# A change to a kernel

A Trainium2 kernel in raw Bass. Each change is traced through the code before it is run; then its result is given, and at the end why.

## The inputs

From the reference program:

~~~python
D_MODEL = 1024
BATCH = 1
SEQ = 512
DEPTH = 2
DEC_BATCH = 8
DEC_SEQ = 8
PAST_LEN = 256
PAGE_SIZE = 128
EPS = 1e-6
DN_HEADS = 4
DN_HEAD_DIM = 128
DN_WIDTH = DN_HEADS * DN_HEAD_DIM
CONV_WIDTH = 4
DN_CHUNK = 64
SWA_GROUPS = ((128, 1), (512, 4), (2048, 16))
N_SWA_GROUPS = len(SWA_GROUPS)
SWA_HEADS = 4
SWA_HEAD_DIM = 64
SWA_WIDTH = N_SWA_GROUPS * SWA_HEADS * SWA_HEAD_DIM
SWA_OUT = SWA_HEADS * SWA_HEAD_DIM
SWA_BLOCK = 128
ROPE_THETA = 10000.0
POOL_WINDOWS = (2, 4, 8, 16)
N_POOL_GROUPS = len(POOL_WINDOWS)
POOL_GROUP = 384
POOL_WIDTH = N_POOL_GROUPS * POOL_GROUP
POOL_BUF = max(POOL_WINDOWS) - 1
N_BRANCH = 3
IN_SIZES = (3 * DN_WIDTH, DN_WIDTH, DN_HEADS, DN_HEADS, 3 * SWA_WIDTH, POOL_WIDTH, N_BRANCH * D_MODEL)
IN_COLS = sum(IN_SIZES)
PEER_KEYS = 128
PEER_EXPERTS = PEER_KEYS * PEER_KEYS
PEER_HEADS = 8
PEER_TOPK = 16
PEER_DKEY = 256
PEER_BLOCK = 128
kernel_name = "hybrid_deltanet_dilated_pool_peer_step"
~~~

The reference program's inputs, by name, type and shape:

~~~text
x_prompt: float32 [1, 512, 1024]
x_sample: float32 [8, 8, 1024]
state_delta: float32 [2, 8, 4, 128, 128]
state_conv: float32 [2, 8, 3, 1536]
cache_win0: float32 [2, 8, 128, 2, 4, 64]
cache_win1: float32 [2, 8, 256, 2, 4, 64]
cache_win2: float32 [2, 8, 256, 2, 4, 64]
state_pool: float32 [2, 8, 15, 1536]
norm_mix: float32 [2, 1024]
w_in: float32 [2, 1024, 8968]
conv_w: float32 [2, 4, 1536]
a_log: float32 [2, 4]
dt_bias: float32 [2, 4]
dn_norm: float32 [2, 128]
w_pool: float32 [2, 4, 384, 384]
pool_scale: float32 [2, 1536]
w_branch: float32 [2, 2304, 1024]
w_out: float32 [2, 1024, 1024]
norm_ffn: float32 [2, 1024]
peer_query: float32 [2, 1024, 2048]
peer_subkeys: float32 [2, 2, 128, 128]
peer_up: float32 [2, 16384, 1024]
peer_down: float32 [2, 16384, 1024]
norm_final: float32 [1024]
~~~

## The kernel

This version passes the check below. Parts that the changes do not touch are left out, as marked.

~~~python
import itertools
import math
import numpy as np
from contextlib import ExitStack
import concourse.bass as bass
from concourse import mybir
F32 = mybir.dt.float32
U32 = mybir.dt.uint32
ALU = mybir.AluOpType
ACT = mybir.ActivationFunctionType
AX = mybir.AxisListType
D = 1024
DEPTH = 2
SEQ, NB, NT = 512, 8, 8
PAST = 256
EPS = 1e-6
H, HD = 4, 128
QKV = 3 * H * HD
CONV = 4
GROUPS = ((128, 1), (512, 4), (2048, 16))
SLOTS, SD = 4, 64
SW = len(GROUPS) * SLOTS * SD
POOLS = (2, 4, 8, 16)
PG = 384
PW = len(POOLS) * PG
PBUF = max(POOLS) - 1
C_Z, C_AB, C_B = QKV, QKV + 512, QKV + 512 + 2 * H
C_U = C_B + 3 * SW
C_G = C_U + PW
IN_COLS = C_G + 3 * D
KEYS, PH, TOPK = 128, 8, 16
EXPERTS = KEYS * KEYS
NQ = PH * 2
P = 128
TILES = 5
KT = D // P
NS = NB * NT
TOK = SEQ + NS
HALF = TOK // 2
# ... lines 40 to 75 left out
    for _, dil in GROUPS[1:]:
# ... lines 77 to 81 left out
    for _, dil in GROUPS[1:]:
        seg.append((PAST + t - np.arange(PAST)[None]) % dil == 0)
    k = np.arange(32)[None]
    for _, dil in GROUPS:
# ... lines 86 to 102 left out
class Semaphores:
    def __init__(self, make, keep, mixing, experts):
        self.loaded = make("loaded")
        self.loaded2 = make("loaded2")
# ... lines 107 to 111 left out
        self.stored = mixing("stored")
# ... lines 113 to 115 left out
        self.pe_b = make("pe_b")
# ... lines 117 to 124 left out
        self.dve_a = make("dve_a")
        self.dve_b = make("dve_b")
        self.dve_c = make("dve_c")
        self.dve_d = make("dve_d")
        self.dve_e = make("dve_e")
        self.pool_a = make("pool_a")
        self.filled = make("filled")
# ... lines 132 to 135 left out
        self.rooted = make("rooted")
# ... lines 137 to 142 stand in the diff
        self.next_mean = experts("next_mean")
        self.next_rooted = experts("next_rooted")
        self.next_rows = experts("next_rows")
        self.next_turned = experts("next_turned")
        self.next_hT_a = experts("next_hT_a")
        self.next_hT_b = experts("next_hT_b")
# ... lines 149 to 155 left out
        self.x_copied = experts("x_copied")
# ... lines 157 to 160 left out
        self.scored = experts("scored")
        self.far_scored = self.act_c
        self.far_sums = self.pe_c
# ... lines 164 to 173 left out
        self.scored0 = experts("scored0")
# ... lines 175 to 201 left out
        self.gate_weights = [keep(f"gate_weights{i}") for i in range(GATE_RING)]
        self.gate_sum = keep("gate_sum")
        self.gate_copied = keep("gate_copied")
        self.gate_stored = [keep(f"gate_stored{i}") for i in range(GATE_OUT)]
# ... lines 206 to 208 left out
AT_MIX, AT_LATE, AT_WORK = 0, 8192, 16384
AT_OC = AT_WORK + 16384
class Room:
    def __init__(self, nc, at, end):
        self.nc, self.at, self.end = nc, at, end
    def __call__(self, name, shape, dt=F32):
        at = self.at
        self.at += -(-4 * math.prod(shape[1:]) // 32) * 32
        assert self.at <= self.end, (name, self.at - self.end)
        return self.nc.alloc_sbuf_tensor_at(fresh(name), shape, dt, offset=at)
# ... lines 219 to 221 left out
    def __init__(self, eng, sem):
        self.eng, self.sem, self.n, self.base = eng, sem, 0, 0
# ... lines 224 to 229 left out
    shape = list(v.shape)
    shape[dim] = n
    return v.broadcast_to(shape)
def table(g, name, rows=P):
    o, n = CONST[name]
    return g.consts[0:rows, o:o + n]
def ident(g, rows=P):
    return table(g, "ident", rows)[:, 0:rows]
def layer(ap, l):
    names = " ".join(f"d{i}" for i in range(len(ap.shape) - 1))
    first = names.split(" ")[0]
    return ap[bass.ds(l, 1)].rearrange(f"a {names} -> (a {first}) {names[len(first) + 1:]}")
# ... lines 242 to 245 left out
    for first, last in g.runs[1 - g.turn]:
        pool.sem_clear(range(first, last + 1))
def clear_single(pool, runs):
    for first, last in runs:
# ... lines 250 to 253 left out
    sb = places.inner.above()
    rows = sb("rows", [P, TILES, D])
    gam, junk, ss = sb("gam", [P, D]), sb("junk", [P, D]), sb("ss", [P, 8])
# ... lines 257 to 329 left out
def project(nc, g, pe, u, weights, rhs, nk, done, free_a, free_b):
    if u >= BANKS_A:
        pe.wait_ge(free_a, u - BANKS_A + 1)
    if u >= BANKS_B:
        pe.wait_ge(free_b, 2 * (u - BANKS_B + 1))
    for k in range(nk):
        nc.tensor.matmul(part_a(g, u), weights(k), rhs(k)[:, 0:HALF], start=k == 0, stop=k == nk - 1)
        last = nc.tensor.matmul(part_b(g, u), weights(k), rhs(k)[:, HALF:TOK], start=k == 0, stop=k == nk - 1)
    last.then_inc(done, 1)
# ... lines 339 to 346 left out
def load_slabs(sp, g, ring, sources, ahead=0):
# ... lines 348 to 355 left out
def slab_ready(eng, g, i, ahead=0):
# ... lines 357 to 360 left out
def rows_of(w):
    return w.rearrange("(k p) c -> p k c", p=P)
EXT = CONV - 1 + SEQ + NB * (CONV - 1 + NT)
EXT_S = CONV - 1 + SEQ
class DeltaPlaces:
    def __init__(self, g, t, l):
        sb = g.space(AT_LATE)
        self.zT, self.cc = sb("zT", [P, 4, TOK]), sb("cc", [P, 12, TOK])
        self.vecs, self.ab = sb("vecs", [P, 64]), sb("ab", [P, TILES, 8])
# ... lines 370 to 387 stand in the diff
    sq, rn = sb("sq", [P, 4, TOK]), sb("rn", [P, NORMED, TOK])
    ones = g.ones
    samples = ext[:, :, EXT_S:EXT].rearrange("p c (b j) -> p c b j", b=NB)
    with nc.Block() as block:
# ... lines 392 to 399 left out
        def _(pe):
            for u in range(16):
# ... lines 402 to 429 left out
                if 0 <= c < NORMED:
                    pe.wait_ge(s.act_e, c + 1)
                    if c:
                        pe.wait_ge(s.dve_d, c)
                    nc.tensor.matmul(g.ps[:, 7, :], ones[:], sq[:, c % 4, 0:SEQ], start=True, stop=True)
                    nc.tensor.matmul(g.ps[:, 5, 0:NS], ones[:], sq[:, c % 4, SEQ:TOK], start=True, stop=True).then_inc(s.pe_e, 1)
        @block.gpsimd
        def _(pool):
            clear_other_set(pool, g)
# ... lines 439 to 453 stand in the diff
                    nc.scalar.copy(ext[:, u, CONV - 1:CONV - 1 + HALF], part_a(g, u)).then_inc(s.act_a, 1)
                else:
                    nc.scalar.activation(zT[:, u - 12, 0:HALF], part_a(g, u), ACT.Silu).then_inc(s.act_a, 1)
                    act.wait_ge(s.dve_a, 2 * (u + 1))
                    nc.scalar.activation(zT[:, u - 12, HALF:TOK], zT[:, u - 12, HALF:TOK], ACT.Silu).then_inc(s.link_act, 1)
# ... lines 459 to 477 left out
        def _(dve):
            link = Link(dve, s.link_dve)
            def convolve(c):
# ... lines 481 to 491 left out
                for w in range(1, CONV):
                    nc.vector.scalar_tensor_tensor(out=out_p, in0=ins_p(w), scalar=wt(w), in1=out_p, op0=ALU.mult,
                                                   op1=ALU.add).then_inc(s.link_dve, 1)
                    link.n += 1
                    last = nc.vector.scalar_tensor_tensor(out=out_s, in0=ins_s(w), scalar=wt(w), in1=out_s,
                                                          op0=ALU.mult, op1=ALU.add)
# ... lines 498 to 504 stand in the diff
                    nc.vector.tensor_copy(ext[:, u, CONV - 1 + HALF:EXT_S], part_b_prompt(g, u)).then_inc(s.dve_a, 1)
                    nc.vector.tensor_copy(samples[:, u, :, CONV - 1:], part_b_samples(g, u)).then_inc(s.dve_a, 1)
                else:
                    nc.vector.tensor_copy(zT[:, u - 12, HALF:TOK], part_b(g, u)).then_inc(s.dve_a, 2)
# ... lines 509 to 551 left out
    bank = lambda b, r, w: g.ps[0:r, b, 0:H * w].rearrange("p (h c) -> p h c", h=H)
# ... lines 553 to 788 left out
    sq, rn, junk = kbg[:, 2, 0:H * NS], kbg[:, 3, 0:H * NS], kbg[:, 3, H * NS:H * NS + HD]
# ... lines 790 to 1072 left out
    next_semaphores(g)
# ... lines 1074 to 1122 stand in the diff
    next_semaphores(g)
    places = g.space(AT_CACHES)
# ... lines 1125 to 1130 left out
WB = 384
# ... lines 1132 to 1144 left out
def window_in(nc, g, t, o, l, slab, vals, vals_s, qkT, qkT_s, gates, sb):
    s = g.s
    ring = (slab, sb("ring", [P, KT, WB]))
# ... lines 1148 to 1245 left out
def window_prompt(nc, g, o, l, vals, vals_s, qkT, gates, caches, sb):
# ... lines 1247 to 1253 left out
        out, at = [], 0
# ... lines 1255 to 1264 left out
    for u, (n, _) in enumerate(units):
# ... lines 1266 to 1275 left out
    with nc.Block() as block:
# ... lines 1277 to 1289 left out
        def _(pe):
# ... lines 1291 to 1304 left out
            def turn(u, q):
# ... lines 1306 to 1311 left out
                last.then_inc(s.pe_b, 1)
            def weigh(u):
                if u == 0:
                    gates.project(pe, 0)
                pe.wait_ge(s.dve_b, u + 1)
                turn(u, 0)
# ... lines 1318 to 1326 stand in the diff
            def values(v):
                n, h0 = units[2 * v]
                tiles = tiles_of(n)
# ... lines 1330 to 1341 left out
        def _(act):
            quad = 0
            def exps(u):
# ... lines 1345 to 1347 left out
                nc.scalar.activation(sc[:, u % 2, 0:w], sc[:, u % 2, 0:w], ACT.Exp, bias=stat[:, u % 2, 1:2], scale=SD ** -0.5,
                                     accum_out=stat[:, u % 2, 2:3]).then_inc(s.act_a, 1)
            exps(0)
            for u in range(len(units)):
# ... lines 1352 to 1357 left out
                for q in range(3):
                    m = min(4, count - 4 * q)
                    if m > 0:
                        act.wait_ge(s.pe_b, quad + 1)
                        nc.scalar.copy(pT[:, u % 2, 4 * q:4 * q + m, :], g.ps[:, shared_bank("quad", u, q), 0:m * P].rearrange("p (k c) -> p k c", k=m)
                                       ).then_inc(s.act_b, 1)
# ... lines 1364 to 1373 stand in the diff
            link = Link(dve, s.link_dve)
# ... lines 1375 to 1411 left out
class Caches:
    def __init__(self, g, t, l, sb):
        self.g, self.t, self.l = g, t, l
        self.keys, self.values = [sb("kc", [P, QUAD, 10, P]), None], sb("vc", [P, QUAD, 5, 256])
# ... lines 1416 to 1422 left out
    def ahead(self, sp):
# ... lines 1424 to 1426 left out
def window_samples(nc, g, t, l, vals_s, qkT_s, gates, caches, turned, low, high, slots):
# ... lines 1428 to 1430 left out
    pT = high("pT", [P, 2, 8, P])
# ... lines 1432 to 1445 stand in the diff
            caches.load_keys(sp, 1, s.map0)
            sp.dma_start(pool_slab(slots, 0), pool_weights(t, l, 0)).then_inc(s.pool_slab, 16)
            sp.wait_ge(s.pe_e, 2)
            caches.load_values(sp, 1, s.loaded2)
# ... lines 1450 to 1456 stand in the diff
                if u == 0:
# ... lines 1458 to 1526 left out
            gate(7)
            turn_sums(2)
# ... lines 1529 to 1540 stand in the diff
                                     accum_out=stat[:, u % 2, 2:3]).then_inc(s.act_b, 1)
# ... lines 1542 to 1566 left out
            gate(6)
            copy_sums(2)
# ... lines 1569 to 1575 stand in the diff
            link = Link(dve, s.link_dve)
            def first(u):
                bank = score_bank(u)
                dve.wait_ge(s.pe_b, u + 1)
# ... lines 1580 to 1616 left out
            for a in range(2):
                rows = slice(a * SD, (a + 1) * SD)
# ... lines 1619 to 1637 left out
UW = UP + NB * US
KEPT = PBUF + NB * PBUF
POOL_UNITS = PW // P
POOL_ORDER = list(reversed(range(POOL_UNITS)))
# ... lines 1642 to 1649 stand in the diff
    s = g.s
    sb, high = g.space(AT_WORK), g.space(AT_OC + PW // P * TOK)
    wp, ext = sb("wp", [P, 2, 3, PG]), sb("ext", [P, 2, 3, UW])
# ... lines 1653 to 1657 left out
    G = len(POOLS)
    maps_in = (s.map0, s.map1)
    group = lambda k: G - 1 - k
# ... lines 1661 to 1664 left out
    with nc.Block() as block:
        @block.sync
        def _(sp):
# ... lines 1668 to 1684 stand in the diff
            for k in range(G):
                sp.wait_ge(s.pool_a, 2 * k + 2)
                sp.dma_start(layer(o["pool"], l)[group(k)], tail[:, k]).then_inc(s.pool_stored, 16)
            sp.wait_ge(s.pool_stored, 16 * G * (l + 1))
        @block.gpsimd
# ... lines 1690 to 1697 stand in the diff
            for k in range(G):
                i = k % 2
                pool.wait_ge(s.dve_a, 6 * k + 6)
                pool.wait_ge(s.dve_b, k + 1)
# ... lines 1702 to 1817 left out
MERGE_RING = 3
# ... lines 1819 to 1825 stand in the diff
        return self.slot(j)[:, 0:18 * P].rearrange("p (k c) -> p k c", k=18)
    def gate(self, j):
# ... lines 1828 to 1834 stand in the diff
        eng.wait_ge(self.g.s.merge_in[j % MERGE_RING], 32 * (self.l * uses + j // MERGE_RING + 1))
class Output:
    ORDER = (4, 0, 1, 2, 3)
    def __init__(self, nc, g, t, l, oc, merge, rows, late):
        self.nc, self.g, self.l, self.merge, self.rows, self.late = nc, g, l, merge, rows, late
        self.src = (g.oa, g.ob, oc)
        self.w_o, self.gamma = rows_of(layer(t["w_out"], l)), t["norm_ffn"][bass.ds(l, 1)]
        sb = g.space(AT_WORK)
        self.merged, self.w_out, self.term = sb("merged", [P, KT, TOK]), sb("w_out", [P, KT, D]), sb("term", [P, TOK])
        mix = g.space(AT_MIX)
        self.gam, self.junk, self.ss = mix("gam", [P, D]), mix("junk", [P, D]), mix("ss", [P, 8])
        self.columns = [(j, b) for j in range(KT) for b in range(3)]
        self.units = len(self.columns)
# ... lines 1848 to 1934 left out
    def vector(self, dve, link, first_route):
# ... lines 1936 to 1948 left out
        for v, n in enumerate(self.ORDER):
# ... lines 1950 to 1963 left out
            if v == 0:
                dve.wait_ge(s.loaded2, 16)
            nc.vector.scalar_tensor_tensor(out=self.rows[0:r, n, :], in0=g.x[0:r, n, :], scalar=root, in1=self.gam[0:r, :],
                                           op0=ALU.mult, op1=ALU.mult).then_inc(s.normed, 1)
# ... lines 1968 to 1974 stand in the diff
            names = "abc"[:len(shape)]
            sizes = dict(zip(names, shape))
            parts.append(room[:, at:at + n].rearrange(f"p ({' '.join(names)}) -> p {' '.join(names)}", **sizes))
            at += n
        self.hT, self.ring, self.keysT = parts
class Router:
    def __init__(self, nc, g, sb, sc, sc0, ids, gates):
        self.nc, self.g, self.sc, self.sc0, self.ids, self.gates = nc, g, sc, sc0, ids, gates
        self.top, self.at = sb("top", [P, 2, TOPK]), sb("at", [P, 2, TOPK], U32)
        self.atf, self.best = sb("atf", [P, 2, TOPK]), sb("best", [P, TOPK])
        self.pos, self.two = sb("pos", [P, TOPK], U32), sb("two", [P, 2, TOPK], U32)
        self.twof, self.num, self.den = sb("twof", [P, 2, TOPK]), sb("num", [P, 2, TOPK]), sb("den", [P, 2, 2])
        self.cand, self.pick = sb("cand", [P, TOPK * TOPK]), sb("pick", [P, 2, TOPK, TOPK])
# ... lines 1988 to 2031 left out
        self.nc.scalar.activation(gt, gt, ACT.Exp, accum_out=self.den[0:r, i % 2, 0:1]).then_inc(s.gate_exp, 1)
# ... lines 2033 to 2044 left out
TOGETHER = 2
HEADS = [(n, h) for h in range(PH) for n in range(TOGETHER)] + [(n, h) for n in range(TOGETHER, TILES) for h in range(PH)]
# ... lines 2047 to 2056 stand in the diff
FIRST_ASKED, REST_ASKED = ((3, 5), (5, 6), (8, 10), (12, 13)), (0, 2)
# ... lines 2058 to 2064 stand in the diff
    if q < EXTENDED:
        return FEW[(q - BEGUN) % len(FEW)]
    return GO_ON[(q - EXTENDED) % len(GO_ON)]
PLACE = [place_of(q) for q in range(PAIRS)]
# ... lines 2069 to 2084 stand in the diff
                sp.wait_ge(s.next_rows, n + 1)
                sp.dma_start(self.o["y_p"][0, n * P:(n + 1) * P], self.rows[:, n]).then_inc(s.y_stored, 16)
            for a in range(2):
                sp.wait_ge(s.next_rows, LAST_TILE + a + 1)
                sp.dma_start(self.o["y_s"].rearrange("b t d -> (b t) d")[:, a * 512:(a + 1) * 512],
# ... lines 2090 to 2116 stand in the diff
             g.ps[:, 4 + half, :].rearrange("p (k c) -> p k c", k=4)[:, :, 0:r]).then_inc((g.s.next_hT_a, g.s.next_hT_b)[half], 1)
    def scale(self, n, columns):
        r = ROWS[n]
        self.nc.vector.scalar_tensor_tensor(out=self.rows[0:r, n, columns], in0=self.g.x[0:r, n, columns], scalar=self.ss[0:r, n:n + 1],
# ... lines 2121 to 2141 stand in the diff
            kk = 4 * half + k
            last = nc.tensor.transpose(g.ps[:, 4 + half, k * P:k * P + r], self.rows[0:r, n, kk * P:(kk + 1) * P], ident(g, r))
# ... lines 2144 to 2161 stand in the diff
        for a in range(2):
            if a:
                act.wait_ge(s.x_half, 1)
# ... lines 2165 to 2171 stand in the diff
            act.wait_ge(s.next_turned, LAST_TILE + 1)
            self.copy_half(nc.scalar.copy, LAST_TILE, 0)
    def bank(self, a):
        return 2 * (LAST_TILE % 2) + a
    def last_vector(self, dve, link):
        nc, g, s = self.nc, self.g, self.g.s
        dve.wait_ge(s.summed, TILES)
        for a in (1, 0):
            if a == 0:
                dve.wait_ge(s.square_half, 2)
            nc.vector.tensor_copy(g.x[0:NS, LAST_TILE, a * 512:(a + 1) * 512], g.ps[0:NS, self.bank(a), :]).then_inc(s.x_half, 1)
        dve.wait_ge(s.square_half, 3)
        root = self.ss[0:NS, LAST_TILE:TILES]
# ... lines 2185 to 2191 stand in the diff
        if self.hT is not None:
            dve.wait_ge(s.next_turned, LAST_TILE + 2)
# ... lines 2194 to 2222 left out
    halves = [(u + v, a) for u in range(0, NQ, 2) for a in range(2) for v in range(2)]
    columns = lambda u, a: slice(NEAR, TOK) if a else slice(P if u < 2 else 0, NEAR)
# ... lines 2225 to 2228 left out
        at = FIRST_ASKED if step == 0 else ASKED
# ... lines 2230 to 2448 left out
def build(nc, t, o):
    with ExitStack() as ctx:
        g = State()
        sb = lambda name, shape, dt=F32: ctx.enter_context(nc.sbuf_tensor(fresh(name), shape, dt))
# ... lines 2453 to 2469 left out
        (keep, _), (mixing, of_mixing), (experts, of_experts) = common(), common(), common()
# ... lines 2471 to 2484 left out
        g.before = sb("before", [P, 1])
        floor, top = nc.sbuf_base, nc.sbuf_top
        floor = -(-floor // 32) * 32
        g.space = lambda at: Room(nc, floor + 4 * at, top)
        g.ps = ctx.enter_context(nc.psum_tensor("ps", [P, 8, 512], F32))
        columns = [g.space(AT_MIX)("hT", [P, KT, TOK]) for l in range(DEPTH)] + [None]
        places = [DeltaPlaces(g, t, l) for l in range(DEPTH)] + [None]
        g.hT = columns[0]
        opening(nc, g, t, places[0])
        for l in range(DEPTH):
# ... lines 2495 to 2499 left out
            gates = window_stage(nc, g, t, o, l, slots, slab)
            oc = g.space(AT_OC)("oc", [P, PW // P, TOK])
            merge = Merge(g, t, l, slots + [g.space(AT_MIX)("slot", [P, SLOT])])
            pool_stage(nc, g, t, o, l, oc, slots, merge, gates)
            ffn = g.space(AT_OC)
# ... lines 2505 to 2517 stand in the diff
def win(i, prompt):
    rows = min(GROUPS[i][0], SEQ if prompt else PAST + NT)
    return (DEPTH, 1 if prompt else NB, rows, 2, SLOTS, SD)
OUTPUTS = [("y_p", (1, SEQ, D)), ("y_s", (NB, NT, D)), ("delta_p", (DEPTH, 1, H, HD, HD)), ("delta_s", (DEPTH, NB, H, HD, HD)),
           ("conv", (DEPTH, P, 12, 27)),
           ("win0_p", win(0, True)), ("win0_s", win(0, False)), ("win1_p", win(1, True)), ("win1_s", win(1, False)),
# ... lines 2524 to 2529 stand in the diff
    vecs = [columns_first(inputs["conv_w"]).transpose(0, 3, 1, 2).reshape(DEPTH, P, 48),
            columns_first(inputs["pool_scale"]).transpose(0, 2, 1), inputs["dn_norm"].reshape(DEPTH, P, 1)]
    keys = np.concatenate([inputs[f"cache_win{i}"][:, :, :, 0] for i in range(3)], axis=2)
    keys = keys.reshape(DEPTH, NB, 5, P, 2, P).transpose(0, 1, 5, 2, 4, 3)
    return {"conv": conv.reshape(DEPTH, P, 12, 24), "pool": pool.reshape(DEPTH, P, POOL_UNITS, NB * PBUF),
            "vecs": np.concatenate(vecs, axis=2), "keys_t": keys.reshape(DEPTH, NB, P, 10, P),
            "subkeys_t": inputs["peer_subkeys"].transpose(0, 3, 1, 2)}
# ... lines 2537 to 2543 left out
    return tuple(np.ascontiguousarray(made[name]) if name in made else r[f"out_{name}"] for name in names)
def kernel(**inputs):
    _names.clear()
    import concourse.bacc as bacc
# ... lines 2548 to 2554 stand in the diff
    arrays["in_consts"] = constants()
    t = {name[3:]: nc.dram_tensor(name, a.shape, mybir.dt.from_np(a.dtype), kind="ExternalInput").ap() for name, a in arrays.items()}
    t["gate_rows"] = nc.dram_tensor("gate_rows", (DEPTH, GATE_UNITS, P, TOK), F32, kind="Internal").ap()
# ... lines 2558 to 2561 left out
~~~

## The check

Each version is built for the chip and then run in the instruction-level simulator with its race detector on. The run must end, and the outputs must be finite and agree with the reference within bounds. A version can fail by a data race, a semaphore race, a deadlock, NaN or inf, wrong values, a read of memory that it has not written, or a refusal by the build. The simulator fills memory that was never written with NaN and refuses most reads of bytes that still belong to an earlier tile.

## Change 1, to the kernel above

~~~diff
--- before.py
+++ after.py
@@ -137,6 +137,8 @@
         self.normed = make("normed")
         self.turned = make("turned")
         self.out_done = make("out_done")
+        self.ahead_weights = [self.dve_a, self.dve_b, self.dve_c]
+        self.ahead_stored = [self.dve_d, self.dve_e]
         self.dots_done = experts("dots_done")
         self.next_gamma = experts("next_gamma")
         self.next_squared = experts("next_squared")
@@ -370,18 +372,16 @@
         self.heads, self.gb = sb("heads", [P, 8]), sb("gb", [P, TILES, 8])
         self.inner, self.chunks = sb.above(), sb.above()
         self.ring = self.inner("ring", [P, 2, 4096])
-        w_in = layer(t["w_in"], l)
-        self.slabs = [rows_of(w_in)[:, :, i * 512:(i + 1) * 512] for i in range(4)]
+        self.slabs = [layer(t["in_delta"], l)[i] for i in range(4)]
     def first_slab(self, i):
         return slab_view(self.ring, i, KT, 512), self.slabs[i]
 def delta_stage(nc, g, t, o, l, slab, places):
-    w_in = layer(t["w_in"], l)
     p = places
-    delta_in(nc, g, t, o, l, w_in, p.zT, p.cc, p.vecs, p.ab, p.heads, p.ring, p.slabs, p.inner)
+    delta_in(nc, g, t, o, l, p.zT, p.cc, p.vecs, p.ab, p.heads, p.ring, p.slabs, p.inner)
     next_semaphores(g)
     delta_chunks(nc, g, t, o, l, p.zT, p.cc, p.vecs, p.ab, p.heads, p.gb, p.chunks, slab)
 NORMED = 2 * H
-def delta_in(nc, g, t, o, l, w_in, zT, cc, vecs, ab, heads, ring, slabs, sb):
+def delta_in(nc, g, t, o, l, zT, cc, vecs, ab, heads, ring, slabs, sb):
     s = g.s
     ext, tail = sb("ext", [P, 12, EXT]), sb("tail", [P, 12, 27])
     old, parts, wab = sb("old", [P, 12, 24]), sb("parts", [P, TOK]), sb("wab", [P, KT, 32])
@@ -439,15 +439,14 @@
             clear_single(pool, g.experts_runs)
             nc.gpsimd.memset(ext[:, :, 0:CONV - 1], 0.0).then_inc(s.filled, 1)
             nc.gpsimd.memset(ab[:], 0.0).then_inc(s.filled, 1)
-            nc.gpsimd.memset(wab[:], 0.0).then_inc(s.filled, 1)
         @block.scalar
         def _(act):
             act.dma_start(vecs[:, 0:61], layer(t["vecs"], l)).then_inc(s.loaded, 16)
             act.dma_start(old[:], layer(t["conv"], l)).then_inc(s.loaded, 16)
             act.dma_start(heads[:, 0:4], t["a_log"][bass.ds(l, 1)].broadcast_to([P, 4])).then_inc(s.loaded3, 16)
             act.dma_start(heads[:, 4:8], t["dt_bias"][bass.ds(l, 1)].broadcast_to([P, 4])).then_inc(s.loaded3, 16)
-            act.wait_ge(s.filled, 3)
-            act.dma_start(wab[:, :, 0:8], rows_of(w_in)[:, :, C_AB:C_AB + 8]).then_inc(s.loaded2, 16)
+            act.wait_ge(s.filled, 2)
+            act.dma_start(wab[:], layer(t["in_ab"], l)).then_inc(s.loaded2, 16)
             for u in range(16):
                 act.wait_ge(s.pe_a, u + 1)
                 if u < 12:
@@ -498,7 +497,7 @@
                     if w < CONV - 1:
                         link(last)
                 last.then_inc(s.dve_c, 1)
-            dve.wait_ge(s.filled, 3)
+            dve.wait_ge(s.filled, 2)
             for u in range(16):
                 dve.wait_ge(s.pe_a, u + 1)
                 if u < 12:
@@ -1074,49 +1073,64 @@
 GATE_UNITS = 3 * KT
 GATE_RING = 3
 GATE_OUT = 2
+class GateRun:
+    def __init__(self, layer_of, halves, before):
+        self.layer, self.halves, self.before = layer_of, halves, before
+        self.per = len(halves)
+        self.total = self.per * GATE_UNITS
+AHEAD = 3 * P
+GATE_RUNS = (GateRun(0, (slice(0, HALF), slice(HALF, TOK)), 0), GateRun(1, (slice(0, AHEAD),), 2 * GATE_UNITS),
+             GateRun(1, (slice(AHEAD, TOK),), 3 * GATE_UNITS))
+RUN_AHEAD = 1
+RUN_OF = (0, 2)
 class Gates:
-    def __init__(self, nc, g, t, l, sb):
-        self.nc, self.g, self.l = nc, g, l
-        self.w = rows_of(layer(t["w_in"], l))
-        self.rows = layer(t["gate_rows"], l)
-        self.ring, self.out = sb("gate_ring", [P, GATE_RING, KT, P]), sb("gate_out", [P, GATE_OUT, TOK])
+    def __init__(self, nc, g, t, run, ring, out, l, weights_in, stored):
+        self.nc, self.g, self.number, self.run = nc, g, l, GATE_RUNS[run]
+        self.w, self.rows = layer(t["in_gate"], self.run.layer), layer(t["gate_rows"], self.run.layer)
+        self.ring, self.out, self.weights_in, self.stored = ring, out, weights_in, stored
+        self.columns = slice(self.run.halves[0].start, self.run.halves[-1].stop)
+    def stored_all(self, eng):
+        for i in range(GATE_OUT):
+            eng.wait_ge(self.stored[i], 16 * (self.number + 1) * (GATE_UNITS // GATE_OUT))
     def load(self, eng, i):
-        j, b = divmod(i, 3)
-        c = C_G + b * D + j * P
-        eng.dma_start(self.ring[:, i % GATE_RING], self.w[:, :, c:c + P]).then_inc(self.g.s.gate_weights[i % GATE_RING], 16)
+        eng.dma_start(self.ring[:, i % GATE_RING], self.w[i]).then_inc(self.weights_in[i % GATE_RING], 16)
     def store(self, eng, i):
-        eng.wait_ge(self.g.s.gate_copied, 2 * (self.l * GATE_UNITS + i + 1))
-        eng.dma_start(self.rows[i], self.out[:, i % GATE_OUT]).then_inc(self.g.s.gate_stored[i % GATE_OUT], 16)
+        eng.wait_ge(self.g.s.gate_copied, self.run.before + self.run.per * (i + 1))
+        width = self.columns.stop - self.columns.start
+        eng.dma_start(self.rows[i][:, self.columns], self.out[:, i % GATE_OUT, 0:width]).then_inc(self.stored[i % GATE_OUT], 16)
         if i + GATE_RING < GATE_UNITS:
             self.load(eng, i + GATE_RING)
-    def project(self, pe, v, bank=7, behind=0):
+    def project(self, pe, v, bank=7, behind=0, hT=None):
         nc, g, s = self.nc, self.g, self.g.s
-        i, at = v // 2, v % 2 * HALF
-        if v % 2 == 0:
-            pe.wait_ge(s.gate_weights[i % GATE_RING], 16 * (self.l * (GATE_UNITS // GATE_RING) + i // GATE_RING + 1))
-        if self.l or v:
-            pe.wait_ge(s.gate_copied, self.l * 2 * GATE_UNITS + v - behind)
+        hT = g.hT if hT is None else hT
+        i, c = v // self.run.per, self.run.halves[v % self.run.per]
+        if v % self.run.per == 0:
+            pe.wait_ge(self.weights_in[i % GATE_RING], 16 * (self.number * (GATE_UNITS // GATE_RING) + i // GATE_RING + 1))
+        if self.run.before + v - behind > 0:
+            pe.wait_ge(s.gate_copied, self.run.before + v - behind)
         for k in range(KT):
-            last = nc.tensor.matmul(g.ps[:, bank, 0:HALF], self.ring[:, i % GATE_RING, k, :], g.hT[:, k, at:at + HALF],
+            last = nc.tensor.matmul(g.ps[:, bank, 0:c.stop - c.start], self.ring[:, i % GATE_RING, k, :], hT[:, k, c],
                                     start=k == 0, stop=k == KT - 1)
         last.then_inc(s.gate_sum, 1)
     def copy(self, act, v, bank=7):
         g, s = self.g, self.g.s
-        i, at = v // 2, v % 2 * HALF
-        if v % 2 == 0 and (self.l or i >= GATE_OUT):
-            act.wait_ge(s.gate_stored[i % GATE_OUT], 16 * (self.l * (GATE_UNITS // GATE_OUT) + i // GATE_OUT))
-        act.wait_ge(s.gate_sum, self.l * 2 * GATE_UNITS + v + 1)
-        self.nc.scalar.copy(self.out[:, i % GATE_OUT, at:at + HALF], g.ps[:, bank, 0:HALF]).then_inc(s.gate_copied, 1)
+        i, c = v // self.run.per, self.run.halves[v % self.run.per]
+        if v % self.run.per == 0 and (self.number or i >= GATE_OUT):
+            act.wait_ge(self.stored[i % GATE_OUT], 16 * (self.number * (GATE_UNITS // GATE_OUT) + i // GATE_OUT))
+        act.wait_ge(s.gate_sum, self.run.before + v + 1)
+        at = c.start - self.columns.start
+        self.nc.scalar.copy(self.out[:, i % GATE_OUT, at:at + c.stop - c.start], g.ps[:, bank, 0:c.stop - c.start]).then_inc(s.gate_copied, 1)
 AT_VALUES, AT_SLAB = AT_LATE + 1536, AT_LATE + 4608
 AT_CACHES = AT_WORK + 10368
 AT_PROMPT = AT_WORK + 22000
 def window_slab(t, l, i):
-    return rows_of(layer(t["w_in"], l))[:, :, C_B + i * WB:C_B + (i + 1) * WB]
+    return layer(t["in_win"], l)[i]
 def window_stage(nc, g, t, o, l, slots, slab):
     late, sb = g.space(AT_LATE), g.space(AT_WORK)
     vals_s, qkT_s = late("vals_s", [P, SW]), late("qkT_s", [P, 12, NS])
     vals = g.space(AT_VALUES)("vals", [P, 4, SW])
-    gates = Gates(nc, g, t, l, sb)
+    gates = Gates(nc, g, t, RUN_OF[l], sb("gate_ring", [P, GATE_RING, KT, P]), sb("gate_out", [P, GATE_OUT, TOK]), l,
+                  g.s.gate_weights, g.s.gate_stored)
     turned = sb.above()
     qkT = sb("qkT", [P, 12, SEQ])
     window_in(nc, g, t, o, l, slab, vals, vals_s, qkT, qkT_s, gates, sb.above())
@@ -1318,9 +1332,10 @@
                 if u % 2 == 0 and u + 2 < len(units):
                     scores(u // 2 + 1)
                 if u:
-                    gates.project(pe, 2 * u)
+                    gates.project(pe, gates.run.per * u)
                 turn(u, 1)
-                gates.project(pe, 2 * u + 1)
+                if gates.run.per == 2:
+                    gates.project(pe, 2 * u + 1)
                 turn(u, 2)
                 if u % 2:
                     values(u // 2)
@@ -1364,10 +1379,10 @@
                         quad += 1
                     if q == 0:
                         if u:
-                            gates.copy(act, 2 * u)
+                            gates.copy(act, gates.run.per * u)
                         if u + 1 < len(units):
                             exps(u + 1)
-                    elif q == 1:
+                    elif q == 1 and gates.run.per == 2:
                         gates.copy(act, 2 * u + 1)
         @block.vector
         def _(dve):
@@ -1432,14 +1447,15 @@
     sc, stat = [low("sc", [P, S_WIDTH]), high("sc", [P, S_WIDTH])], low("stat", [P, 2, 4])
     sums = low("sums", [P, 2, P])
     mask = table(g, "smask")
-    first_gate = 2 * 4 * SLOTS
+    first_gate = gates.run.per * 4 * SLOTS
+    gates_left = gates.run.total - first_gate
     gate_bank = lambda i: 0 if i % 2 else 7
     score_bank = lambda u: 3 + 2 * (u % 2)
     with nc.Block() as block:
         @block.gpsimd
         def _(pool):
             clear_other_set(pool, g)
-            for i in range(first_gate // 2 - 1, GATE_UNITS - 1):
+            for i in range(4 * SLOTS - 1, GATE_UNITS - 1):
                 gates.store(pool, i)
         @block.sync
         def _(sp):
@@ -1450,7 +1466,8 @@
         @block.tensor
         def _(pe):
             def gate(i):
-                gates.project(pe, first_gate + i, gate_bank(i), 1 if i else 0)
+                if i < gates_left:
+                    gates.project(pe, first_gate + i, gate_bank(i), 1 if i else 0)
             def scores(u):
                 half, pair = S_UNITS[u]
                 bank = score_bank(u)
@@ -1529,12 +1546,13 @@
             values(3)
             gate(8)
             turn_sums(3)
-            for i in range(9, 2 * GATE_UNITS - first_gate):
+            for i in range(9, gates_left):
                 gate(i)
         @block.scalar
         def _(act):
             def gate(i):
-                gates.copy(act, first_gate + i, gate_bank(i))
+                if i < gates_left:
+                    gates.copy(act, first_gate + i, gate_bank(i))
             def exps(u):
                 act.wait_ge(s.dve_e, u + 1)
                 nc.scalar.activation(sc[u % 2][:], sc[u % 2][:], ACT.Exp, bias=stat[:, u % 2, 1:2], scale=SD ** -0.5,
@@ -1569,7 +1587,7 @@
             turned(3)
             gate(7)
             copy_sums(3)
-            for i in range(8, 2 * GATE_UNITS - first_gate):
+            for i in range(8, gates_left):
                 gate(i)
         @block.vector
         def _(dve):
@@ -1642,8 +1660,7 @@
 POOL_SLABS = POOL_UNITS // 4
 SLOT = 4096
 def pool_weights(t, l, i):
-    c = C_U + (POOL_SLABS - 1 - i) * 512
-    return rows_of(layer(t["w_in"], l))[:, :, c:c + 512]
+    return layer(t["in_pool"], l)[POOL_SLABS - 1 - i]
 def pool_slab(slots, i):
     return slots[(i + 1) % 2][:].rearrange("p (k c) -> p k c", k=KT)
 def pool_stage(nc, g, t, o, l, oc, slots, merge, gates):
@@ -1668,17 +1685,16 @@
             sp.dma_start(old[:], layer(t["pool"], l)).then_inc(s.loaded, 16)
             sp.dma_start(pool_slab(slots, 1), pool_weights(t, l, 1)).then_inc(s.slab0, 16)
             for k in range(2):
-                sp.dma_start(wp[:, k], rows_of(layer(t["w_pool"], l)[group(k)])).then_inc(maps_in[k], 16)
+                sp.dma_start(wp[:, k], layer(t["w_pool"], l)[group(k)]).then_inc(maps_in[k], 16)
             sp.wait_ge(s.slab_free, 1)
             sp.dma_start(pool_slab(slots, 2), pool_weights(t, l, 2)).then_inc(s.slab1, 16)
             sp.wait_ge(s.pe_d, 6)
-            sp.dma_start(wp[:, 0], rows_of(layer(t["w_pool"], l)[group(2)])).then_inc(maps_in[0], 16)
+            sp.dma_start(wp[:, 0], layer(t["w_pool"], l)[group(2)]).then_inc(maps_in[0], 16)
             sp.wait_ge(s.slab_free, 2)
-            for i in range(GATE_OUT):
-                sp.wait_ge(s.gate_stored[i], 16 * (l + 1) * (GATE_UNITS // GATE_OUT))
+            gates.stored_all(sp)
             merge.load(sp, 0)
             sp.wait_ge(s.pe_d, 12)
-            sp.dma_start(wp[:, 1], rows_of(layer(t["w_pool"], l)[group(3)])).then_inc(maps_in[1], 16)
+            sp.dma_start(wp[:, 1], layer(t["w_pool"], l)[group(3)]).then_inc(maps_in[1], 16)
             sp.wait_ge(s.slab_free, 3)
             merge.load(sp, 1)
             merge.load(sp, 2)
@@ -1690,8 +1706,7 @@
         def _(pool):
             clear_other_set(pool, g)
             gates.store(pool, GATE_UNITS - 1)
-            for i in range(GATE_OUT):
-                pool.wait_ge(s.gate_stored[i], 16 * (l + 1) * (GATE_UNITS // GATE_OUT))
+            gates.stored_all(pool)
             for i in range(2):
                 nc.gpsimd.memset(ext[:, i, :, 0:PBUF], 0.0).then_inc(s.filled, 1)
             pool.wait_ge(s.filled, 2)
@@ -1819,7 +1834,7 @@
 class Merge:
     def __init__(self, g, t, l, slots):
         self.g, self.l, self.slots = g, l, slots
-        self.w_b, self.logits = rows_of(layer(t["w_branch"], l)), layer(t["gate_rows"], l)
+        self.w_b, self.logits = layer(t["w_branch"], l), layer(t["gate_rows"], l)
     def slot(self, j):
         return self.slots[j % MERGE_RING]
     def weights(self, j):
@@ -1828,7 +1843,7 @@
         return self.slot(j)[:, 18 * P:18 * P + 3 * TOK].rearrange("p (b c) -> p b c", b=3)
     def load(self, sp, j):
         sem = self.g.s.merge_in[j % MERGE_RING]
-        sp.dma_start(self.weights(j), self.w_b[:, :, j * P:(j + 1) * P]).then_inc(sem, 16)
+        sp.dma_start(self.weights(j), self.w_b[j]).then_inc(sem, 16)
         sp.dma_start(self.gate(j), self.logits[3 * j:3 * j + 3].rearrange("b p c -> p b c")).then_inc(sem, 16)
     def loaded(self, eng, j):
         uses = len(range(j % MERGE_RING, KT, MERGE_RING))
@@ -1968,7 +1983,7 @@
         self.turned(dve, nc.vector.tensor_copy, self.ORDER[-1], 1)
 class Late:
     def __init__(self, room):
-        self.places = room[:].rearrange("p (i d) -> p i d", i=LATE)
+        self.places = room[:, 0:LATE * 2 * D].rearrange("p (i d) -> p i d", i=LATE)
         parts, at = [], 0
         for shape in ((KT, TOK), (3, KT, P), (2, P)):
             n = math.prod(shape)
@@ -2047,10 +2062,11 @@
 BY_GROUP = [(n, h * TOPK + c) for n, h in HEADS[:(TILES - 1) * PH] for c in range(0, TOPK, GROUP)]
 BY_GROUP += [(TILES - 1, c) for c in range(0, COUNT[TILES - 1], GROUP)]
 TILE_END = [max(i for i, (m, c) in enumerate(BY_GROUP) if m == n) for n in range(TILES)]
-EARLY, MIXED, LATE = 8, 2, 4
+EARLY, MIXED, LATE = 8, 2, 2
+LATE_WORDS = 4 * 2 * D
 PLACES = EARLY + MIXED + LATE
 AT_MIXED = AT_MIX + 4096
-EXTENDED = 236
+EXTENDED = 244
 Q_RING = 3
 NEAR = 2 * P
 ASKED = ((0, 2), (3, 4), (6, 9), (11, 13))
@@ -2058,7 +2074,7 @@
 FREE_FIRST = 3
 BEGIN, BEGUN = (8, 9, 7, 0, 1, 2, 3, 4, 5, 6), 90
 FEW = (7, 0, 1, 2, 3, 4, 5, 6)
-GO_ON = (10, 11, 12, 13, 1, 2, 3, 4, 5, 6, 7, 0)
+GO_ON = (10, 11, 1, 2, 3, 4, 0, 5, 6, 7)
 def place_of(q):
     if q < BEGUN:
         return BEGIN[q % len(BEGIN)]
@@ -2069,16 +2085,42 @@
 USES = [PLACE.count(i) for i in range(PLACES)]
 LAST = [max([k for k in range(q) if PLACE[k] == PLACE[q]], default=-1) for q in range(PAIRS)]
 TURN = [PLACE[:q].count(PLACE[q]) for q in range(PAIRS)]
-NEXT_AT = TILE_END[TILES - 2] + 5
 LAST_TILE = TILES - 1
+ROUTES_DONE = TILE_END[TOGETHER - 1] + (len(HEADS) - 1) * 4 - TILE_END[TOGETHER - 1] // 2
+BATCHES = ((0, 1, 2), ROUTES_DONE + 3), ((3,), TILE_END[TILES - 2] + 5)
+GATES_AT = BATCHES[0][1] + 15
+def batch_of(n):
+    return next(i for i, (tiles, _) in enumerate(BATCHES) if n in tiles)
+def squares_at(i):
+    return [n for tiles, start in BATCHES for n in tiles if i == start + n - tiles[0]]
+def means_at(i):
+    return [tiles for tiles, start in BATCHES if i == start + len(tiles) + 1]
+def roots_at(i):
+    return [tiles for tiles, start in BATCHES if i == start + len(tiles) + 2]
+def rows_at(i):
+    return [n for tiles, start in BATCHES for n in tiles if i == start + len(tiles) + 4 + 2 * (n - tiles[0])]
+def turns_at(i):
+    return rows_at(i - 2)
+def gates_at(i):
+    v, late = divmod(i - GATES_AT, 2)
+    return [v] if 0 <= v < GATE_RUNS[RUN_AHEAD].total and not late else []
 class NextNorm:
     def __init__(self, nc, g, t, l, o, rows, hT, places):
         self.nc, self.g, self.t, self.l, self.o, self.rows, self.hT, self.places = nc, g, t, l, o, rows, hT, places
         self.gamma = t["norm_mix"][bass.ds(l + 1, 1)] if hT is not None else t["norm_final"]
         sb = g.space(AT_MIX + KT * TOK)
         self.gam, self.junk, self.ss, self.spare = sb("gam", [P, D]), sb("junk", [P, D]), sb("ss", [P, 8]), sb("spare", [P, 8])
+        if hT is not None:
+            late = g.space(AT_LATE + LATE * 2 * D)
+            self.ahead = Gates(nc, g, t, RUN_AHEAD, late("gate_ring", [P, GATE_RING, KT, P]), late("gate_out", [P, GATE_OUT, AHEAD]), 0,
+                               g.s.ahead_weights, g.s.ahead_stored)
     def sync(self, sp):
         s, g = self.g.s, self.g
+        if self.hT is not None:
+            sp.wait_ge(s.pe_b, NQ)
+            sp.wait_ge(s.far_sums, NQ)
+            for i in range(GATE_RING):
+                self.ahead.load(sp, i)
         sp.dma_start(self.gam[:], self.gamma.broadcast_to([P, D])).then_inc(s.next_gamma, 16)
         if self.hT is None:
             for n in range(LAST_TILE):
@@ -2090,27 +2132,32 @@
                              self.rows[0:NS, LAST_TILE, a * 512:(a + 1) * 512]).then_inc(s.y_stored, 16)
             sp.wait_ge(s.y_stored, 16 * (LAST_TILE + 2))
         else:
+            for i in range(GATE_UNITS):
+                self.ahead.store(sp, i)
+            self.ahead.stored_all(sp)
             for i in range(2):
                 sp.wait_ge(s.downs_done, PAIRS - 4 + 2 * i)
                 to, src = self.places.first_slab(i)
                 sp.dma_start(to, src).then_inc(s.in_slab[i], 16)
     def scalar(self, act, i):
         nc, g, s = self.nc, self.g, self.g.s
-        at = i - NEXT_AT
-        if 0 <= at < LAST_TILE:
-            if at == 0:
+        for n in squares_at(i):
+            if n == 0:
                 act.wait_ge(s.routed, len(HEADS))
             else:
-                act.wait_ge(s.next_squared, at)
-            act.wait_ge(s.x_copied, at + 1)
-            nc.scalar.activation(self.junk[:], g.x[:, at, :], ACT.Square, accum_out=self.ss[:, at:at + 1]).then_inc(s.next_squared, 1)
-        if at == LAST_TILE + 2:
-            act.wait_ge(s.next_mean, 1)
-            nc.scalar.activation(self.ss[:, 0:LAST_TILE], self.ss[:, 0:LAST_TILE], ACT.Sqrt).then_inc(s.next_rooted, 1)
-        n, late = divmod(at - 10, 2)
-        if self.hT is not None and 0 <= n < LAST_TILE and not late:
-            act.wait_ge(s.next_turned, n + 1)
-            self.copy_half(nc.scalar.copy, n, 0)
+                act.wait_ge(s.next_squared, n)
+            act.wait_ge(s.x_copied, n + 1)
+            nc.scalar.activation(self.junk[:], g.x[:, n, :], ACT.Square, accum_out=self.ss[:, n:n + 1]).then_inc(s.next_squared, 1)
+        for tiles in roots_at(i):
+            act.wait_ge(s.next_mean, batch_of(tiles[0]) + 1)
+            batch = self.ss[:, tiles[0]:tiles[-1] + 1]
+            nc.scalar.activation(batch, batch, ACT.Sqrt).then_inc(s.next_rooted, 1)
+        if self.hT is not None:
+            for n in turns_at(i):
+                act.wait_ge(s.next_turned, n + 1)
+                self.copy_half(nc.scalar.copy, n, 0)
+            for v in gates_at(i):
+                self.ahead.copy(act, v, 6 + v % 2)
     def copy_half(self, copy, n, half):
         g, r = self.g, ROWS[n]
         copy(self.hT[:, 4 * half:4 * half + 4, cols(n)],
@@ -2121,21 +2168,21 @@
                                             in1=self.gam[0:r, columns], op0=ALU.mult, op1=ALU.mult).then_inc(self.g.s.next_rows, 1)
     def vector(self, dve, link, i):
         nc, s = self.nc, self.g.s
-        at = i - NEXT_AT
-        if at == LAST_TILE + 1:
-            dve.wait_ge(s.next_squared, LAST_TILE)
-            link(nc.vector.tensor_scalar(self.ss[:, 0:LAST_TILE], self.ss[:, 0:LAST_TILE], 1.0 / D, EPS, ALU.mult, ALU.add))
-            nc.vector.reciprocal(self.ss[:, 0:LAST_TILE], self.ss[:, 0:LAST_TILE]).then_inc(s.next_mean, 1)
-        n, late = divmod(at - 8, 2)
-        if 0 <= n < LAST_TILE and not late:
+        for tiles in means_at(i):
+            batch = self.ss[:, tiles[0]:tiles[-1] + 1]
+            dve.wait_ge(s.next_squared, tiles[-1] + 1)
+            link(nc.vector.tensor_scalar(batch, batch, 1.0 / D, EPS, ALU.mult, ALU.add))
+            nc.vector.reciprocal(batch, batch).then_inc(s.next_mean, 1)
+        for n in rows_at(i):
+            if n == BATCHES[batch_of(n)][0][0]:
+                dve.wait_ge(s.next_rooted, batch_of(n) + 1)
             if n == 0:
-                dve.wait_ge(s.next_rooted, 1)
                 dve.wait_ge(s.next_gamma, 16)
             self.scale(n, slice(0, D))
-        n, late = divmod(at - 10, 2)
-        if self.hT is not None and 0 <= n < LAST_TILE and not late:
-            dve.wait_ge(s.next_turned, n + 1)
-            self.copy_half(nc.vector.tensor_copy, n, 1)
+        if self.hT is not None:
+            for n in turns_at(i):
+                dve.wait_ge(s.next_turned, n + 1)
+                self.copy_half(nc.vector.tensor_copy, n, 1)
     def turn(self, pe, n, half):
         nc, g, s, r = self.nc, self.g, self.g.s, ROWS[n]
         for k in range(4):
@@ -2144,18 +2191,27 @@
         return last
     def tensor(self, pe, i):
         s = self.g.s
-        n, late = divmod(i - NEXT_AT - 10, 2)
-        if self.hT is not None and 0 <= n < LAST_TILE and not late:
+        if self.hT is None:
+            return
+        for n in turns_at(i):
             pe.wait_ge(s.next_rows, n + 1)
             if n:
                 pe.wait_ge(s.next_hT_a, n)
                 pe.wait_ge(s.next_hT_b, n)
             self.turn(pe, n, 0)
             self.turn(pe, n, 1).then_inc(s.next_turned, 1)
+        for v in gates_at(i):
+            if v == 0:
+                pe.wait_ge(s.scored0, NQ)
+                pe.wait_ge(s.scored, NQ)
+                pe.wait_ge(s.far_scored, 2 * NQ)
+                pe.wait_ge(s.next_hT_a, len(BATCHES[0][0]))
+                pe.wait_ge(s.next_hT_b, len(BATCHES[0][0]))
+            self.ahead.project(pe, v, 6 + v % 2, 1 if v else 0, self.hT)
     def last_scalar(self, act):
         nc, g, s = self.nc, self.g, self.g.s
         act.wait_ge(s.next_squared, LAST_TILE)
-        act.wait_ge(s.next_rooted, 1)
+        act.wait_ge(s.next_rooted, len(BATCHES))
         nc.scalar.activation(self.spare[:, 2:3], self.ss[:, 0:1], ACT.Sqrt).then_inc(s.square_half, 1)
         act.wait_ge(s.summed, TILES)
         act.wait_ge(s.square_half, 1)
@@ -2165,7 +2221,7 @@
                 act.wait_ge(s.square_half, 2)
             nc.scalar.activation(self.junk[0:NS, 0:512], g.ps[0:NS, self.bank(a), :], ACT.Square, accum_out=self.spare[0:NS, a:a + 1]
                                  ).then_inc(s.square_half, 1)
-        act.wait_ge(s.next_mean, 2)
+        act.wait_ge(s.next_mean, len(BATCHES) + 1)
         root = self.ss[0:NS, LAST_TILE:TILES]
         nc.scalar.activation(root, root, ACT.Sqrt).then_inc(s.next_rooted, 1)
         if self.hT is not None:
@@ -2185,7 +2241,7 @@
         link(nc.vector.tensor_tensor(root, self.spare[0:NS, 0:1], self.spare[0:NS, 1:2], ALU.add))
         link(nc.vector.tensor_scalar(root, root, 1.0 / D, EPS, ALU.mult, ALU.add))
         nc.vector.reciprocal(root, root).then_inc(s.next_mean, 1)
-        dve.wait_ge(s.next_rooted, 2)
+        dve.wait_ge(s.next_rooted, len(BATCHES) + 1)
         dve.wait_ge(s.x_half, 2)
         for a in range(2):
             self.scale(LAST_TILE, slice(a * 512, (a + 1) * 512))
@@ -2505,13 +2561,14 @@
             rows, ids, gates = ffn("rows", [P, TILES, D]), ffn("ids", [P, TILES, CHOICES], U32), ffn("gates", [P, TILES, CHOICES])
             sc, sc0 = g.space(AT_MIX)("sc", [P, NQ, TILES - 1, KEYS]), ffn("sc", [P, 2, 2, KEYS])
             router = Router(nc, g, ffn, sc, sc0, ids, gates)
-            late = Late(g.space(AT_LATE)("late", [P, LATE * 2 * D]))
-            w_q = lambda u: rows_of(layer(t["peer_query"], l))[:, :, u * P:(u + 1) * P]
+            late = Late(g.space(AT_LATE)("late", [P, LATE_WORDS]))
+            w_q = lambda u: layer(t["peer_query"], l)[u]
             out = Output(nc, g, t, l, oc, merge, rows, late)
             score_expert_stage(nc, g, t, l, rows, sc, sc0, ids, gates, router, late, w_q, out, ffn,
                                NextNorm(nc, g, t, l, o, rows, columns[l + 1], places[l + 1]))
 TABLES = ("peer_up", "peer_down")
-TURNED = ("state_conv", "state_pool", "conv_w", "pool_scale", "dn_norm", "peer_subkeys")
+TURNED = ("state_conv", "state_pool", "conv_w", "pool_scale", "dn_norm", "peer_subkeys",
+          "w_in", "w_pool", "w_branch", "peer_query")
 INPUTS = ["x_prompt", "x_sample", "state_delta", "state_conv", "cache_win0", "cache_win1", "cache_win2", "state_pool",
           "norm_mix", "w_in", "conv_w", "a_log", "dt_bias", "dn_norm", "w_pool", "pool_scale", "w_branch", "w_out",
           "norm_ffn", "peer_query", "peer_subkeys", "peer_up", "peer_down", "norm_final"]
@@ -2524,6 +2581,20 @@
            ("win2_p", win(2, True)), ("win2_s", win(2, False)), ("pool", (DEPTH, len(POOLS), P, 3, KEPT))]
 def columns_first(a):
     return a.reshape(a.shape[:-1] + (a.shape[-1] // P, P))
+def blocks_first(w, width):
+    shape = w.shape[:-2] + (w.shape[-2] // P, P, w.shape[-1] // width, width)
+    lead = tuple(range(len(shape) - 4))
+    n = len(lead)
+    return w.reshape(shape).transpose(lead + (n + 2, n + 1, n, n + 3))
+def turned_weights(inputs):
+    w_in = inputs["w_in"]
+    delta, pool, gate = w_in[:, :, 0:C_AB], w_in[:, :, C_U:C_G], w_in[:, :, C_G:]
+    ab = np.concatenate([w_in[:, :, C_AB:C_B], np.zeros((DEPTH, D, 24), np.float32)], axis=2)
+    gate = blocks_first(gate, P).reshape(DEPTH, 3, KT, P, KT, P).transpose(0, 2, 1, 3, 4, 5)
+    return {"in_delta": blocks_first(delta, 512), "in_ab": blocks_first(ab, 32)[:, 0], "in_win": blocks_first(w_in[:, :, C_B:C_U], WB),
+            "in_pool": blocks_first(pool, 512), "in_gate": gate.reshape(DEPTH, GATE_UNITS, P, KT, P),
+            "w_pool": blocks_first(inputs["w_pool"], PG)[:, :, 0], "w_branch": blocks_first(inputs["w_branch"], P),
+            "peer_query": blocks_first(inputs["peer_query"], P)}
 def turned_inputs(inputs):
     conv = columns_first(inputs["state_conv"]).transpose(0, 4, 3, 1, 2)
     pool = columns_first(inputs["state_pool"]).transpose(0, 4, 3, 1, 2)
@@ -2548,7 +2619,7 @@
     from concourse.bass_utils import run_bass_kernel_spmd as run
     nc = bacc.Bacc("TRN2", target_bir_lowering=False, num_devices=1)
     arrays = {f"in_{name}": np.ascontiguousarray(inputs[name]) for name in INPUTS if name not in TURNED}
-    for name, a in turned_inputs(inputs).items():
+    for name, a in itertools.chain(turned_inputs(inputs).items(), turned_weights(inputs).items()):
         arrays[f"in_{name}"] = np.ascontiguousarray(a)
     arrays["in_norm_final"] = arrays["in_norm_final"].reshape(1, D)
     arrays["in_peer"] = np.concatenate([arrays.pop(f"in_{name}") for name in TABLES], axis=2)
~~~

### Trace

1. The hunks in order.
- Semaphores: aliases `ahead_weights` = dve_a..c and `ahead_stored` = dve_d, dve_e.
- Delta: slabs come from `in_delta`; `wab` from `in_ab`; one memset goes; `filled` waits 3→2.
- `Gates`: three `GATE_RUNS`, one or two column ranges per unit.
- Window prompt and samples: gate calls scaled by `run.per`, guarded by `gates_left`.
- Pool, merge, query: weights from pre-blocked arrays; `stored_all`.
- `Late`: two places instead of four; `EXTENDED` 244; new `GO_ON`.
- `NextNorm`: two batches, and layer 1's gates for columns 0:384 run in layer 0's expert stage, banks 6 and 7, ring and out in the late room.
- Host: `blocks_first`, `turned_weights`, `TURNED`.

2. Are the host layouts right? For `w_in[:, :, 0:2048]`, `blocks_first` reshapes to (2,8,128,4,512) and transposes (0,3,2,1,4) to (2,4,128,8,512). `layer(...)[i]` is [128,8,512], the old slab. `ab` has 8+24=32 columns; `[:, 0]` leaves (2,128,8,32), matching `wab`. Window: 2304/384=6 blocks. Pool: three blocks, indexed `POOL_SLABS - 1 - i` as the old column was. `w_pool`: (2,4,3,128,1,384) goes to (2,4,1,128,3,384), and `[:, :, 0]` gives [128,3,384] per group. The branch block is [128,18,128] and the query block [128,8,128]. All equal their destinations.

3. Is the gate order kept? The old column was `C_G + b * D + j * P`, block 8b+j. Reshape (3,KT) and transposing those axes gives index 3j+b=i, agreeing with `self.w[i]`. Unit 5 (j=1, b=2) takes old block 17. Closed.

4. Removing the `wab` memset: do its bytes have a writer? The DMA fills all of [P,8,32], the last 24 columns with zeros. Two `filled` increments remain and both printed waits ask for 2. No printed wait asks for 3.

5. Cumulative counters. Run 0 makes 48 copies, run 1 makes 24 (before=48), and run 2 makes 24 (before=72). Run 1, v=0 waits `gate_copied` 48; v=1 waits 48, behind=1; v=23 waits 70, so the same-bank copy v-2 is done. Run 2, v=0 waits 72. Its weights wait is 16*(8+0+1)=144, since layer 0 left 128 on each ring semaphore and run 1 did not touch them. Its out slots wait 16*(12+i//2); layer 0 left 192. `stored_all` asks 384. All agree.

6. Prompt and sample gates in layer 1. `first_gate`=16 and `gates_left`=8. Prompt issues v=u for u=0..15: 0 at the top of `weigh(0)`, the rest by `if u:`. ACT's copies of u follow the same guard; the copy for u=0 is in left-out lines. Samples accept gate(0)..gate(7) on both PE and ACT, drop gate(8), and `range(9, 8)` and `range(8, 8)` are empty. Layer 0: 32+16=48. The samples' stores start at unit 15, and pool stage stores unit 23, waiting 72+24=96. Could PE and ACT wait in a ring? Both skip the same indices, so neither waits for a dropped gate.

7. Widths. Halves of 288, then 384, then 192 fp32 columns: each is within one 512-column bank. Run 2 copies to out 0:192 and stores to DRAM 384:576; run 1 stores 0:384. The layer 1 ranges are disjoint and `merge.load` reads both. Run 1 is covered by `self.ahead.stored_all(sp)`, 16*12=192 on each of two semaphores, before that SP program ends. Run 2 is covered by `gates.stored_all(sp)` before `merge.load(sp, 0)`. The Trainium skill's page on DMA says that only the full count means landed; these are full counts, and successive stores on one semaphore are ultimately waited to the total.

8. Can an intermediate count be met by a later DMA? Slot i%3 is reloaded only after `gate_copied` of unit i, which needs PE to have passed the wait on load i. So one load per ring semaphore is in flight. For out, store i+2 follows copy i+2, which waits for store i. No sharing in flight.

9. Late room space. It starts at word 8192 and ends at 16384. Places 10 and 11 take 4096 words. The ahead ring is 3*8*128=3072 and out 2*384=768, ending at 8192+4096+3840=16128. It fits below `AT_WORK`.

10. Those bytes overlap `Late` parts: hT 0..4608, ring 4608..7680, keysT 7680..7936. The ahead ring covers 4096..7168, so the tail of hT and most of the query ring. Loads wait `s.pe_b` 16 and `s.far_sums` 16, the near and far score sums. The out buffer covers 7168..7936, keysT included. ACT writes it only after PE's gate sum, behind `scored0`, `scored` and `far_scored` 32. The increments are in left-out lines; names and counts are consistent.

11. Do banks 6 and 7 collide with scoring or transposes? Transposes use 4 and 5, and the last tile's sum uses 0 and 1 (`2 * (4 % 2) + a`). Gate v=0 also waits for all scores. Use of 6 and 7 after scoring is not printed.

12. Schedule. `ROUTES_DONE` uses four steps per head; GROUP is left out. With GROUP=2, `TILE_END` is 127 for tile 1, 191, 255, 287. `ROUTES_DONE`=127+156-63=220. Batch 0 squares at 223, 224, 225; mean 227, root 228, rows 230, 232, 234, turns 232, 234, 236. Gates run 238, 240, ..., 284, below 288. Batch 1 begins 260: mean 262, root 263, row 265, turn 267. With GROUP=4, batch 0 would start after the last group at 143, so 2 is the consistent value.

13. Batch counters. DVE waits `next_squared` 3, then 4; `next_mean` reaches 1, 2 and, for the last tile, 3; ACT asks 1, 2, 3. `next_rooted` likewise, with DVE asking 1 before row 0, 2 before row 3, 3 in `last_vector`. Square n=3 waits 3 before reusing `junk`. The turn of n waits hT counts n. The first gate waits `next_hT_a` and `next_hT_b` at 3, so hT columns 0:384 are written before being read.

14. Does the earlier norm overwrite live data? Row 0 in `rows` is rewritten after the square, which waits `x_copied` 1, and the tile's dots precede its sum. hT lies over `sc`; ACT waits `routed` 40 before the first square, and every later write hangs on that chain. The `gam` load has a wait outside the printed lines.

15. Do the last gathers clash with the next slabs? PAIRS=576 under these counts. q=572..575 give (q-244)%10=8, 9, 0, 1: places 6, 7, 10, 11. If early places are 2048 words each from 16384, slab 0 (from about 17568) meets places 0..2 and slab 1 meets 2..4. None is among the last four. The join is sound too: q=236..243 use 1,2,3,4,5,6,7,0, then 10,11,1,2,3,4,0; place 0 returns after seven.

16. Deadlock in the expert loop? PE gate v waits ACT's copy from two iterations earlier and SP's load; in its loop of stores and loads SP waits ACT copies only, once the score sums are done. `first_slab` follows the stores and nothing in the ring needs it. ACT waiting for PE in the same iteration matches the turn pattern.

17. Aliases: dve_a..e must carry no other increment in the expert stage. The printed lines of `Output` and `NextNorm` use other names (`normed`, `next_*`, `summed`). Remaining uses are left out, so this is the least certain place.

18. Weighing: every printed count, shape and range closes. The riskiest access is the ahead ring's DMA over the query hT and ring, closed by `sp.wait_ge(s.far_sums, NQ)` with `sp.wait_ge(s.pe_b, NQ)`. The alias of the dve semaphores follows in risk. The forecast is a pass.

Verdict before the run: it passes the check (chance of passing: 75 in 100).

### Result

The version passed the check. It also gave the right result on a Trainium2 chip.

## Why change 1 passed

A near version failed with a semaphore race:

~~~text
SemaphoreRace: Pool (I-19372) clears semaphore 123:dve_d_0 from 192 to 0 but is not ordered after these increments of it, which may then land after it:
  SP (I-6052) (incremented it to 192)
~~~

From that version to this one:

~~~diff
--- before.py
+++ after.py
@@ -2135,4 +2135,5 @@
             for i in range(GATE_UNITS):
                 self.ahead.store(sp, i)
+            self.ahead.stored_all(sp)
             for i in range(2):
                 sp.wait_ge(s.downs_done, PAIRS - 4 + 2 * i)
~~~

The riskiest new point is the reuse of `dve_d` and `dve_e` as `ahead_stored` by DMAs that SP issues. `clear_other_set` on Pool clears these semaphores with `pool.sem_clear(range(first, last + 1))`, so every increment of this stage must be ordered before the clear.

Each of the two semaphores takes 12 stores, 16*12 = 192. ACT's copy of unit i waits for `16 * (i // 2)` on it. For unit 22 on `dve_d` and unit 23 on `dve_e` that is 176. So the last store, from 176 to 192, meets no wait in the copies. `self.ahead.stored_all(sp)` waits for 192 on both, and SP then goes on to its remaining waits.

The near version lacks only that line. Its message names exactly this: Pool clears `dve_d_0` "from 192 to 0", unordered after the SP increment "to 192", likely the store of unit 22. `dve_e` stands alike, though not named.

The rule that decides, that a clear must be ordered after every earlier increment of its semaphore, comes from the message; the Trainium skill's page on DMA adds that only the full count shows the data landed. The line also completes layer 0's writes of columns 0:384 before layer 1's `merge.load` reads them; a failure there is not run.

The trace in hindsight. The forecast was right. Step 7 decided the data side: it found `self.ahead.stored_all(sp)` and recounted 16*12=192, which holds. It used the wait only for the `gate_rows` data. No step asked what clears `dve_d` and `dve_e`, the risk the near version shows. Step 17 came closest, asking only about other increments; the pass settles that doubt for this run.

Step 15 has "from about 17568": 8192+2304+6912+64+40+8+40 gives 17560, and the place overlaps stay as stated. Steps 12 and 15 rest on a guessed GROUP=2 and PAIRS=576, and step 15 on assumed early places. Step 16 has PE gate v wait for a copy "from two iterations earlier"; that copy, of v-2, is two gates earlier, which is four loop steps by step 12, and the conclusion stands. Steps 10, 11 and 14 lean on left-out lines. The pass shows no failure there.

To carry over. When a change lends a per-stage semaphore to DMA completions, check that something waits for the last increment before the stage's semaphore set is cleared; waits that only guard buffer reuse can stop one increment short, here at 176 of 192.
